# Prompt attention loop: order of the probability transposes, their copies and the value products within a step

A Trainium2 kernel in raw Bass, reviewed for correctness before it was run.

## The reference

~~~python
import functools
import jax, jax.numpy as jnp
from jax import lax
import numpy as np
D_MODEL = 1024
BATCH = 1
SEQ = 512
DEPTH = 2
DEC_BATCH = 8
DEC_SEQ = 4
PAST_LEN = 2048
PAGE_SIZE = 128
HEAD_DIM = 64
N_HEADS_A = 6
D_A = N_HEADS_A * HEAD_DIM
D_B = 384
N_BLOCKS_B = 6
BLOCK_B = D_B // N_BLOCKS_B
N_HEADS_C = 4
DK_C = 64
DV_C = 64
D_C = N_HEADS_C * DV_C
D_MIX = D_A + D_B + D_C
DILATED_CONFIGS = ((128, 1), (512, 4), (2048, 16))
MAX_WINDOW = 2048
LOCAL_BLK = 128
CONV_W = 4
LRU_C = 8.0
MLSTM_CHUNK = 128
D_FF = 2816
D_PLE = 256
EPS = 1e-6
NEG = -1e30
SPLIT_SIZES = (D_A, D_A, D_A, D_B, D_B, D_C, D_C, D_C, D_C, N_HEADS_C, N_HEADS_C)
SPLIT_IDX = tuple(int(s) for s in np.cumsum(SPLIT_SIZES)[:-1])
N_IN = int(sum(SPLIT_SIZES))
kernel_name = "hybrid_dilated_rglru_mlstm_step"
def _rms(x, g):
    xf = x.astype(jnp.float32)
    y = xf * lax.rsqrt(jnp.mean(jnp.square(xf), axis=-1, keepdims=True) + EPS)
    return (y * g.astype(jnp.float32)).astype(x.dtype)
def _swiglu(x, wg, wu, wd):
    return (jax.nn.silu(x @ wg) * (x @ wu)) @ wd
def _dilated_prompt(q, k, v, window, dil):
    B, S, H, Dh = q.shape
    L = S // dil
    nb = -(-L // LOCAL_BLK)
    Lp = nb * LOCAL_BLK
    n_back = window // dil
    def to_blocks(t):
        t = t.reshape(B, L, dil, H, Dh)
        t = jnp.pad(t, ((0, 0), (0, Lp - L), (0, 0), (0, 0), (0, 0)))
        return t.reshape(B, nb, LOCAL_BLK, dil, H, Dh)
    def with_prev(t):
        prev = jnp.pad(t, ((0, 0), (1, 0), (0, 0), (0, 0), (0, 0), (0, 0)))[:, :nb]
        return jnp.concatenate([prev, t], axis=2)
    qb = to_blocks(q)
    kb = with_prev(to_blocks(k))
    vb = with_prev(to_blocks(v))
    s = jnp.einsum('bnqrhd,bnkrhd->bnrhqk', qb, kb).astype(jnp.float32) * (Dh ** -0.5)
    qi = jnp.arange(LOCAL_BLK)[:, None]
    ki = jnp.arange(2 * LOCAL_BLK)[None, :]
    dist = LOCAL_BLK + qi - ki
    band = (dist >= 0) & (dist <= n_back)
    not_first = jnp.arange(nb)[:, None, None] > 0
    valid = band[None] & (not_first | (ki >= LOCAL_BLK)[None])
    valid = valid[None, :, None, None]
    s = jnp.where(valid, s, NEG)
    m = jnp.max(s, axis=-1)
    p = jnp.where(valid, jnp.exp(s - m[..., None]), 0.0)
    den = jnp.sum(p, axis=-1)
    num = jnp.einsum('bnrhqk,bnkrhd->bnqrhd', p, vb.astype(jnp.float32))
    num = num.reshape(B, Lp, dil, H, Dh)[:, :L].reshape(B, S, H, Dh)
    def stat(t):
        return jnp.transpose(t, (0, 1, 4, 2, 3)).reshape(B, Lp, dil, H)[:, :L].reshape(B, S, H)
    return num, stat(m), stat(den)
def _dilated_sample(q, kc, vc, window, dil):
    B, T, H, Dh = q.shape
    W = kc.shape[1] - T
    n = window // dil + 1
    idx = W + jnp.arange(T)[:, None] - dil * jnp.arange(n)[None, :]
    valid = (idx >= 0)[None, :, None, :]
    flat = jnp.maximum(idx, 0).reshape(-1)
    kg = jnp.take(kc, flat, axis=1).reshape(B, T, n, H, Dh)
    vg = jnp.take(vc, flat, axis=1).reshape(B, T, n, H, Dh)
    s = jnp.einsum('bthd,btnhd->bthn', q, kg).astype(jnp.float32) * (Dh ** -0.5)
    s = jnp.where(valid, s, NEG)
    m = jnp.max(s, axis=-1)
    p = jnp.where(valid, jnp.exp(s - m[..., None]), 0.0)
    den = jnp.sum(p, axis=-1)
    num = jnp.einsum('bthn,btnhd->bthd', p, vg.astype(jnp.float32))
    return num, m, den
def _combine(parts):
    M = functools.reduce(jnp.maximum, [m for _, m, _ in parts])
    num = sum(nm * jnp.exp(m - M)[..., None] for nm, m, _ in parts)
    den = sum(d * jnp.exp(m - M) for _, m, d in parts)
    return num / den[..., None]
def _lin_op(left, right):
    a1, b1 = left
    a2, b2 = right
    return a1 * a2, a2 * b1 + b2
def _rglru(xb, conv_buf, h0, w):
    B, T, _ = xb.shape
    xp = jnp.concatenate([conv_buf.astype(xb.dtype), xb], axis=1)
    xc = w['conv_b'] + sum(xp[:, j:j + T] * w['conv_w'][j] for j in range(CONV_W))
    new_buf = xp[:, T:]
    xr = xc.reshape(B, T, N_BLOCKS_B, BLOCK_B)
    r = jax.nn.sigmoid(jnp.einsum('btnc,ncd->btnd', xr, w['w_rg_a']).reshape(B, T, D_B) + w['b_rg_a'])
    i = jax.nn.sigmoid(jnp.einsum('btnc,ncd->btnd', xr, w['w_rg_x']).reshape(B, T, D_B) + w['b_rg_x'])
    log_a = -LRU_C * r.astype(jnp.float32) * jax.nn.softplus(-w['lru_lambda'].astype(jnp.float32))
    a = jnp.exp(log_a)
    b = jnp.sqrt(-jnp.expm1(2.0 * log_a)) * (i * xc).astype(jnp.float32)
    b = b.at[:, 0].add(a[:, 0] * h0.astype(jnp.float32))
    _, h = lax.associative_scan(_lin_op, (a, b), axis=1)
    return h, h[:, -1], new_buf
def _mlstm_chunk(carry, inp):
    C, n, m = carry
    q, k, v, ig, lf = inp
    L = q.shape[1]
    b = jnp.cumsum(lf, axis=1)
    Dm = b[:, :, None, :] - b[:, None, :, :] + ig[:, None, :, :]
    causal = jnp.tril(jnp.ones((L, L), dtype=bool))[None, :, :, None]
    Dm = jnp.where(causal, Dm, NEG)
    inter = b + m[:, None, :]
    mt = jnp.maximum(inter, jnp.max(Dm, axis=2))
    Wt = jnp.exp(Dm - mt[:, :, None, :])
    wi = jnp.exp(inter - mt)
    A = Wt * jnp.einsum('bthd,bshd->btsh', q, k)
    num = jnp.einsum('btsh,bshd->bthd', A, v) + wi[..., None] * jnp.einsum('bthk,bhkv->bthv', q, C)
    den = jnp.sum(A, axis=2) + wi * jnp.einsum('bthk,bhk->bth', q, n)
    h = num / jnp.maximum(jnp.abs(den), jnp.exp(-mt))[..., None]
    m_new = mt[:, -1]
    ws = jnp.exp(b[:, -1:] - b + ig - m_new[:, None])
    wc = jnp.exp(b[:, -1] + m - m_new)
    C_new = wc[..., None, None] * C + jnp.einsum('bsh,bshk,bshv->bhkv', ws, k, v)
    n_new = wc[..., None] * n + jnp.einsum('bsh,bshk->bhk', ws, k)
    return (C_new, n_new, m_new), h
def _mlstm(q, k, v, ig, lf, C0, n0, m0):
    B, T = q.shape[:2]
    chunk = MLSTM_CHUNK if T % MLSTM_CHUNK == 0 else T
    nc = T // chunk
    def split(t):
        t = t.astype(jnp.float32)
        return jnp.moveaxis(t.reshape((B, nc, chunk) + t.shape[2:]), 1, 0)
    xs = (split(q), split(k), split(v), split(ig), split(lf))
    (C, n, m), h = lax.scan(_mlstm_chunk, (C0, n0, m0), xs)
    h = jnp.moveaxis(h, 0, 1).reshape(B, T, N_HEADS_C, DV_C)
    return h, C, n, m
def _token_mixing(u, w, cache):
    B, T, _ = u.shape
    z = u @ w['w_in']
    qa, ka, va, xb, gb, qc, kc, vc, oc, ic, fc = jnp.split(z, SPLIT_IDX, axis=-1)
    qa = qa.reshape(B, T, N_HEADS_A, HEAD_DIM)
    ka = ka.reshape(B, T, N_HEADS_A, HEAD_DIM)
    va = va.reshape(B, T, N_HEADS_A, HEAD_DIM)
    if cache is None:
        parts = [_dilated_prompt(qa, ka, va, wd, dl) for wd, dl in DILATED_CONFIGS]
        keep = min(MAX_WINDOW, T)
        new_k, new_v = ka[:, T - keep:], va[:, T - keep:]
        conv_buf = jnp.zeros((B, CONV_W - 1, D_B), u.dtype)
        h0 = jnp.zeros((B, D_B), jnp.float32)
        C0 = jnp.zeros((B, N_HEADS_C, DK_C, DV_C), jnp.float32)
        n0 = jnp.zeros((B, N_HEADS_C, DK_C), jnp.float32)
        m0 = jnp.zeros((B, N_HEADS_C), jnp.float32)
    else:
        k_cache, v_cache, conv_buf, h0, C0, n0, m0 = cache
        kcat = jnp.concatenate([k_cache.astype(ka.dtype), ka], axis=1)
        vcat = jnp.concatenate([v_cache.astype(va.dtype), va], axis=1)
        parts = [_dilated_sample(qa, kcat, vcat, wd, dl) for wd, dl in DILATED_CONFIGS]
        new_k, new_v = ka, va
    ya = _rms(_combine(parts).reshape(B, T, D_A).astype(u.dtype), w['g_out_a'])
    hb, hT, new_buf = _rglru(xb, conv_buf, h0, w)
    yb = _rms(jax.nn.gelu(gb) * hb.astype(u.dtype), w['g_out_b'])
    qc = qc.reshape(B, T, N_HEADS_C, DK_C)
    kc = kc.reshape(B, T, N_HEADS_C, DK_C) * (DK_C ** -0.5)
    vc = vc.reshape(B, T, N_HEADS_C, DV_C)
    igc = ic.astype(jnp.float32) + w['b_mlstm_i'].astype(jnp.float32)
    lfc = jax.nn.log_sigmoid(fc.astype(jnp.float32) + w['b_mlstm_f'].astype(jnp.float32))
    hc, C1, n1, m1 = _mlstm(qc, kc, vc, igc, lfc, C0.astype(jnp.float32),
                            n0.astype(jnp.float32), m0.astype(jnp.float32))
    hc = jax.nn.sigmoid(oc).reshape(B, T, N_HEADS_C, DV_C) * hc.astype(u.dtype)
    yc = _rms(hc, w['g_out_c'].reshape(N_HEADS_C, DV_C)).reshape(B, T, D_C)
    y = jnp.concatenate([ya, yb, yc], axis=-1) @ w['w_out']
    return y, (new_k, new_v, new_buf, hT, C1, n1, m1)
def _layer(x, pe, w, cache):
    f1 = _swiglu(_rms(x, w['g_f1_pre']), w['w_f1_gate'], w['w_f1_up'], w['w_f1_down'])
    x = x + 0.5 * _rms(f1, w['g_f1_post'])
    ymix, st = _token_mixing(_rms(x, w['g_mix_pre']), w, cache)
    x = x + _rms(ymix, w['g_mix_post'])
    f2 = _swiglu(_rms(x, w['g_f2_pre']), w['w_f2_gate'], w['w_f2_up'], w['w_f2_down'])
    x = x + 0.5 * _rms(f2, w['g_f2_post'])
    gate = jax.nn.sigmoid(_rms(x, w['g_ple_pre']) @ w['w_ple_gate'])
    x = x + _rms(gate * (pe.astype(x.dtype) @ w['w_ple_proj']), w['g_ple_post'])
    return x, st
def setup_inputs(seed: int = 0) -> dict:
    key = jax.random.key(seed)
    keys = iter(jax.random.split(key, 64))
    f32 = jnp.float32
    def nrm(shape, scale):
        return jax.random.normal(next(keys), shape, f32) * scale
    def gain(shape):
        return 1.0 + nrm(shape, 0.02)
    W_BUF = min(MAX_WINDOW, PAST_LEN)
    u = jax.random.uniform(next(keys), (DEPTH, D_B), f32, minval=0.9, maxval=0.999)
    s = u ** (1.0 / LRU_C)
    lam = jnp.log(s) - jnp.log1p(-s)
    return {
        'x_prompt': nrm((BATCH, SEQ, D_MODEL), 1.0),
        'x_sample': nrm((DEC_BATCH, DEC_SEQ, D_MODEL), 1.0),
        'cache_k': nrm((DEPTH, DEC_BATCH, W_BUF, N_HEADS_A, HEAD_DIM), 1.0),
        'cache_v': nrm((DEPTH, DEC_BATCH, W_BUF, N_HEADS_A, HEAD_DIM), 1.0),
        'state_conv': nrm((DEPTH, DEC_BATCH, CONV_W - 1, D_B), 1.0),
        'state_h': nrm((DEPTH, DEC_BATCH, D_B), 0.5),
        'state_C': nrm((DEPTH, DEC_BATCH, N_HEADS_C, DK_C, DV_C), 0.3),
        'state_n': nrm((DEPTH, DEC_BATCH, N_HEADS_C, DK_C), 0.3),
        'state_m': nrm((DEPTH, DEC_BATCH, N_HEADS_C), 1.0),
        'p_prompt': nrm((DEPTH, BATCH, SEQ, D_PLE), 1.0),
        'p_sample': nrm((DEPTH, DEC_BATCH, DEC_SEQ, D_PLE), 1.0),
        'g_f1_pre': gain((DEPTH, D_MODEL)),
        'w_f1_gate': nrm((DEPTH, D_MODEL, D_FF), D_MODEL ** -0.5),
        'w_f1_up': nrm((DEPTH, D_MODEL, D_FF), D_MODEL ** -0.5),
        'w_f1_down': nrm((DEPTH, D_FF, D_MODEL), D_FF ** -0.5),
        'g_f1_post': gain((DEPTH, D_MODEL)),
        'g_mix_pre': gain((DEPTH, D_MODEL)),
        'w_in': nrm((DEPTH, D_MODEL, N_IN), D_MODEL ** -0.5),
        'conv_w': nrm((DEPTH, CONV_W, D_B), CONV_W ** -0.5),
        'conv_b': nrm((DEPTH, D_B), 0.01),
        'w_rg_a': nrm((DEPTH, N_BLOCKS_B, BLOCK_B, BLOCK_B), BLOCK_B ** -0.5),
        'b_rg_a': nrm((DEPTH, D_B), 0.01),
        'w_rg_x': nrm((DEPTH, N_BLOCKS_B, BLOCK_B, BLOCK_B), BLOCK_B ** -0.5),
        'b_rg_x': nrm((DEPTH, D_B), 0.01),
        'lru_lambda': lam,
        'b_mlstm_i': nrm((DEPTH, N_HEADS_C), 0.1),
        'b_mlstm_f': jnp.linspace(3.0, 6.0, N_HEADS_C, dtype=f32)[None] + nrm((DEPTH, N_HEADS_C), 0.1),
        'g_out_a': gain((DEPTH, D_A)),
        'g_out_b': gain((DEPTH, D_B)),
        'g_out_c': gain((DEPTH, D_C)),
        'w_out': nrm((DEPTH, D_MIX, D_MODEL), D_MIX ** -0.5),
        'g_mix_post': gain((DEPTH, D_MODEL)),
        'g_f2_pre': gain((DEPTH, D_MODEL)),
        'w_f2_gate': nrm((DEPTH, D_MODEL, D_FF), D_MODEL ** -0.5),
        'w_f2_up': nrm((DEPTH, D_MODEL, D_FF), D_MODEL ** -0.5),
        'w_f2_down': nrm((DEPTH, D_FF, D_MODEL), D_FF ** -0.5),
        'g_f2_post': gain((DEPTH, D_MODEL)),
        'g_ple_pre': gain((DEPTH, D_MODEL)),
        'w_ple_gate': nrm((DEPTH, D_MODEL, D_MODEL), D_MODEL ** -0.5),
        'w_ple_proj': nrm((DEPTH, D_PLE, D_MODEL), D_PLE ** -0.5),
        'g_ple_post': gain((DEPTH, D_MODEL)),
    }
def reference(x_prompt, x_sample, cache_k, cache_v, state_conv, state_h, state_C, state_n, state_m,
              p_prompt, p_sample, g_f1_pre, w_f1_gate, w_f1_up, w_f1_down, g_f1_post, g_mix_pre,
              w_in, conv_w, conv_b, w_rg_a, b_rg_a, w_rg_x, b_rg_x, lru_lambda, b_mlstm_i, b_mlstm_f,
              g_out_a, g_out_b, g_out_c, w_out, g_mix_post, g_f2_pre, w_f2_gate, w_f2_up, w_f2_down,
              g_f2_post, g_ple_pre, w_ple_gate, w_ple_proj, g_ple_post):
    xp, xs = x_prompt, x_sample
    sp = [[] for _ in range(7)]
    ss = [[] for _ in range(7)]
    for i in range(DEPTH):
        w = dict(
            g_f1_pre=g_f1_pre[i], w_f1_gate=w_f1_gate[i], w_f1_up=w_f1_up[i], w_f1_down=w_f1_down[i],
            g_f1_post=g_f1_post[i], g_mix_pre=g_mix_pre[i], w_in=w_in[i], conv_w=conv_w[i],
            conv_b=conv_b[i], w_rg_a=w_rg_a[i], b_rg_a=b_rg_a[i], w_rg_x=w_rg_x[i], b_rg_x=b_rg_x[i],
            lru_lambda=lru_lambda[i], b_mlstm_i=b_mlstm_i[i], b_mlstm_f=b_mlstm_f[i],
            g_out_a=g_out_a[i], g_out_b=g_out_b[i], g_out_c=g_out_c[i], w_out=w_out[i],
            g_mix_post=g_mix_post[i], g_f2_pre=g_f2_pre[i], w_f2_gate=w_f2_gate[i],
            w_f2_up=w_f2_up[i], w_f2_down=w_f2_down[i], g_f2_post=g_f2_post[i],
            g_ple_pre=g_ple_pre[i], w_ple_gate=w_ple_gate[i], w_ple_proj=w_ple_proj[i],
            g_ple_post=g_ple_post[i])
        xp, st_p = _layer(xp, p_prompt[i], w, None)
        cache_i = (cache_k[i], cache_v[i], state_conv[i], state_h[i], state_C[i], state_n[i], state_m[i])
        xs, st_s = _layer(xs, p_sample[i], w, cache_i)
        for j in range(7):
            sp[j].append(st_p[j])
            ss[j].append(st_s[j])
    k_prompt, v_prompt, conv_prompt, h_prompt, C_prompt, n_prompt, m_prompt = [jnp.stack(a) for a in sp]
    k_sample, v_sample, conv_sample, h_sample, C_sample, n_sample, m_sample = [jnp.stack(a) for a in ss]
    return (xp, xs, k_prompt, v_prompt, k_sample, v_sample, conv_prompt, conv_sample,
            h_prompt, h_sample, C_prompt, C_sample, n_prompt, n_sample, m_prompt, m_sample)
_drawn_inputs = setup_inputs
def setup_inputs(seed=0):
    import zlib
    import numpy as np
    out = dict(_drawn_inputs(seed))
    spreads = {}
    factors = {'g_f1_post': 2.974,
     'b_rg_a': 24.224,
     'b_rg_x': 8.0,
     'g_out_a': 18.238,
     'g_out_b': 16.651,
     'g_out_c': 21.08,
     'g_mix_post': 3.218,
     'g_f2_pre': 5.156,
     'g_f2_post': 7.713,
     'g_ple_pre': 25.114,
     'g_ple_post': 11.722}
    for name, (base, spread) in spreads.items():
        noise = np.random.default_rng([zlib.crc32(name.encode()), seed]).standard_normal(out[name].shape)
        drawn = base * np.exp(spread * noise) if base else spread * noise
        out[name] = __import__('jax').numpy.asarray(drawn.astype(out[name].dtype))
    for name, factor in factors.items():
        out[name] = (out[name] * factor).astype(out[name].dtype)
    return out
~~~

## The kernel before

This version passed the check below.

Parts that the change does not touch are left out, as marked.

~~~python
import numpy as np
from contextlib import ExitStack
import concourse.bass as bass
from concourse import mybir
F32 = mybir.dt.float32
F32R = mybir.dt.float32r
ALU = mybir.AluOpType
ACT = mybir.ActivationFunctionType
EXP_LN = "natural_log_exp_and_others"
P = 128
DEPTH, D, SEQ, NB, NT = 2, 1024, 512, 8, 4
TOK = SEQ + NB * NT
HALF = TOK // 2
DFF, HD, HA, HC, DB, DPLE = 2816, 64, 6, 4, 384, 256
KT = D // P
FT = DFF // P
W_BUF = 2048
KEYS = 512 + 384
KEYS_NEW = 16
KS = KEYS + KEYS_NEW
EPS = 1e-6
NEG = -1e30
LOW = -3.0e38
SCALE = HD ** -0.5
ZXB, ZGB, ZGATE, ZQC, ZKC, ZVC, ZOC, ZQ, ZK, ZV, NZ = 0, 3, 6, 7, 9, 11, 13, 15, 18, 21, 24
Z_ORDER = (*range(ZXB, ZQC), ZOC, ZOC + 1, *range(ZQC, ZOC), *range(ZV, NZ), *range(ZK, ZV), *range(ZQ, ZK))
E_TURN, E_ROWS, E_MEM = 15, 16, 18
C_UP, C_DOWN, C_IN, C_OUT, C_PJ, C_PG = 2 * FT, 3 * KT, NZ, KT, 2, KT
CH_F1 = 0
CH_D1 = CH_F1 + C_UP
CH_IN = CH_D1 + C_DOWN
CH_OUT = CH_IN + C_IN
CH_F2 = CH_OUT + C_OUT
CH_D2 = CH_F2 + C_UP
CH_PJ = CH_D2 + C_DOWN
CH_PG = CH_PJ + C_PJ
CHUNKS = CH_PG + C_PG
DOWN_BLOCKS = (8, 7, 7)
C_OA = KT // 2
X_F1, X_D1, X_IN, X_OB = CH_F1, CH_D1, CH_IN, CH_OUT
X_OA = X_OB + KT
X_F2 = X_OA + C_OA
X_D2 = X_F2 + C_UP
X_PJ = X_D2 + C_DOWN
X_PG = X_PJ + C_PJ
X_ALL = X_PG + C_PG
A_BLOCKS = DB // P
B_BLOCKS = KT - A_BLOCKS
(G_F1PRE, G_F1POST, G_MIXPRE, G_MIXPOST, G_F2PRE, G_F2POST, G_PLEPRE, G_PLEPOST) = range(0, 64, 8)
CONV_W, CONV_B, B_RA, B_RX, LAM, G_A, G_B, G_C, B_I, B_F, NPAR = 64, 76, 79, 82, 85, 88, 91, 94, 96, 97, 98
D_HALF1, D_HALF2, D_SPNEG, D_SPPOS, ND = 0, 8, 16, 19, 22
K_ID, K_ONE, K_BLK = 0, 128, 256
K_PADD, K_PMUL = 384, 896
K_SADD = 1408
K_SMUL = K_SADD + KS
K_SELH = K_SMUL + KS
K_SEL2 = K_SELH + 512
K_RST = K_SEL2 + 256
RING = 4
NCONST = K_RST + TOK
CON = K_SADD - SEQ
S_CP, S_CS, S_HP, S_HS, NSB = 0, 9, 81, 84, 108
GELU_1 = 2.0 * (2.0 / np.pi) ** 0.5
GELU_3 = GELU_1 * 0.044715
PAIRS = 12
STEPS_A = 15
S_KA, S_KB, S_MAX, S_SUM, S_TURN = (2, 5), (3, 7), (3, 7), (4, 8), (5, 11)
S_VA, S_VB, S_COPY, S_OUT = (8, 12), (10, 13), (10, 13), (11, 14)
KV_HALF = 3 * KEYS // 2
N_F1, N_MIX, N_OUT, N_F2, N_PLE = 0, 2 * KT, 4 * KT, 5 * KT, 7 * KT
TAIL = (1, 4, 1, 1)
SQ_AT = [sum(KT + n for n in TAIL[:m]) for m in range(5)]
ADD_AT = [sum(KT - 3 + n for n in TAIL[:m]) for m in range(5)]
TAIL_AT = [sum(TAIL[:m]) for m in range(5)]
# ... lines 75 to 80 left out
EARLY = ((3, ZGB, ZXB), (4, ZGB + 1, ZXB + 1), (5, ZGB + 2, ZXB + 2), (6, ZVC, ZKC), (7, ZVC + 1, ZKC + 1))
Y_TILES = (ZGATE, ZQC, ZQC + 1, ZOC, ZOC + 1)
FILL_STEP, FILL_END = 3, 12
LINKS_ACT, LINKS_DVE, LINKS_POOL, LINKS_PE = 17, 59, 1, 0
# ... lines 85 to 101 left out
def build(nc, I, O):
    x_in, weights, par, rgw, consts, pe_in = I["x"], I["weights"], I["par"], I["rgw"], I["consts"], I["pe"]
    ctx = ExitStack()
    with ctx:
# ... lines 106 to 192 left out
        counts, _, _ = place("counts", [P, SEQ], at=a_xh)
        ptp = [place(f"ptp_{i}", [P, 2, 4, P], at=a)[0] for i, a in enumerate((a_e, a_sq))]
        ps_, _, _ = place("psm", [P, KS], at=a_r)
        ge, _, e = place("ge", [P, 3, TOK], at=a_sq)
# ... lines 197 to 199 left out
        psum = ctx.enter_context(nc.psum_tensor("psum", [P, 8, 512], F32))
# ... lines 201 to 204 left out
        Y_FF, Y_Z = ([v[:, k] for k in range(KT)] for v in (y_ff, y_z))
        Y_OUT = [xl_y[:, k] for k in range(3)] + [z2[:, k] for k in Y_TILES]
# ... lines 207 to 213 left out
        def signal(name, per_layer, unit=1):
            return Signal(ctx.enter_context(nc.semaphore(name)), per_layer, unit)
# ... lines 216 to 304 left out
        ml_ready = signal("mask_logs_ready", 1)
        s_done = signal("scores_done", PAIRS)
        rm_ready = signal("row_max_found", 24)
        mx_ready = signal("row_max_ready", 24)
        e_ready = signal("exp_ready", 24)
        ri_ready = signal("row_sum_inverse_ready", 24)
        p_done = signal("probs_ready", 24)
        pt_done = signal("probs_transposed", 24)
        pt_ready = signal("probs_token_major", 24)
        o_done = signal("attention_out_done", PAIRS)
        o_ready = signal("attention_out_ready", PAIRS)
        smx_ready = signal("sample_row_max_ready", 2)
        se_ready = signal("sample_exp_ready", 2)
# ... lines 318 to 419 left out
        def _(pe):
# ... lines 421 to 470 left out
            def gate_up(L, s):
                G = L * X_ALL + (X_F1, X_F2)[s]
# ... lines 473 to 529 left out
            def mix_tensor(pe, L):
                G = L * X_ALL + X_IN
# ... lines 532 to 676 left out
                def fill(u, bank):
                    d, h = u // 2, u % 2
                    G = L * X_ALL + X_OB + d
# ... lines 680 to 691 left out
                def scores(j):
# ... lines 693 to 700 left out
                    ins.then_inc(s_done.sem, 1)
                def turn(j):
                    if j == 0:
                        pe.wait_ge(tm_ready.sem, tm_ready.at(L, 11))
                    for u in (2 * j, 2 * j + 1):
                        pe.wait_ge(p_done.sem, p_done.at(L, u + 1))
                        if j:
                            pe.wait_ge(pt_ready.sem, pt_ready.at(L, u - 1))
                        for kb in range(j % 4 + 1):
                            ins = pe.transpose(psum[:, 4 + u % 2, kb * P:(kb + 1) * P],
                                               pp[:, u % 4, kb * P:(kb + 1) * P], ident)
                        ins.then_inc(pt_done.sem, 1)
                def values(j):
                    c, qb = j // 4, j % 4
                    pe.wait_ge(pt_ready.sem, pt_ready.at(L, 2 * j + 2))
                    if j:
                        pe.wait_ge(o_ready.sem, o_ready.at(L, j))
                    for kb in range(qb + 1):
                        for p, r in enumerate(half_rows):
                            h = 2 * c + p
                            ins = pe.matmul(psum[r, 6, 0:P], vt[:, kb, h * HD:(h + 1) * HD],
                                            ptp[j % 2][:, p, kb, :], start=(kb == 0), stop=(kb == qb))
                    ins.then_inc(o_done.sem, 1)
                cut = KS // 2
                def key_rows(half):
                    pieces = []
                    for c in range(3):
                        for k0, k1 in ((0, cut), (cut, KEYS)):
                            lo_, hi_ = max(k0, KV_HALF * half - c * KEYS), min(k1, KV_HALF * (half + 1) - c * KEYS)
                            if lo_ < hi_:
                                pieces.append((c, lo_, hi_, 2 + k0 // cut, lo_ - k0))
                    return pieces
                def sample_scores(g, half):
                    if half == 0 and g:
                        pe.wait_ge(spt_ready.sem, spt_ready.at(L, 2))
                    if half == 0 and g == 0:
                        pe.wait_ge(q_ready.sem, q_ready.at(L, 1))
                    for j in range(4):
                        pe.wait_ge(kv_loaded[half][j].sem, kv_loaded[half][j].at(L, g + 1))
                    pe.nop(nofuse=True)
                    for c, k0, k1, bank, o in key_rows(half):
                        at = c * KEYS + k0 - half * KV_HALF
                        for j in range(4):
                            ins = pe.matmul(psum[32 * j:32 * j + 32, bank, o:o + k1 - k0], qbd[:, 4 * g + j, c, :],
                                            kv[:, half, j, at:at + k1 - k0], start=(c == 0), stop=(c == 2))
                    if half:
                        for c in range(3):
                            new = z[:, ZK + c, SEQ + KEYS_NEW * g:SEQ + KEYS_NEW * (g + 1)]
                            for j in range(4):
                                ins = pe.matmul(psum[32 * j:32 * j + 32, 3, KEYS - cut:KS - cut],
                                                qbd[:, 4 * g + j, c, :], new, start=(c == 0), stop=(c == 2))
                    ins.then_inc(kv_used.sem, 1)
                def sample_turn(g):
                    pe.wait_ge(sp_done.sem, sp_done.at(L, g + 1))
                    if g:
                        pe.wait_ge(so_ready.sem, so_ready.at(L, 1))
                    for q in range(2):
                        for kb in range(4 * q, 4 * q + 4):
                            n = P if kb < 7 else KEYS_NEW
                            ins = pe.transpose(psum[0:n, 2 + q, kb % 4 * P:(kb % 4 + 1) * P],
                                               ps_[:, kb * P:kb * P + n], ident)
                        ins.then_inc(spt_done.sem, 1)
                def sample_values(g, half):
                    if half == 0:
                        pe.wait_ge(spt_ready.sem, spt_ready.at(L, 2 * g + 2))
                        pe.wait_ge(smx_ready.sem, smx_ready.at(L, 2))
                    for j in range(4):
                        pe.wait_ge(kv_loaded[half][j].sem, kv_loaded[half][j].at(L, g + 3))
                    pe.nop(nofuse=True)
                    for kb in range(7):
                        lo_, hi_ = max(kb * 384, half * KV_HALF), min((kb + 1) * 384, (half + 1) * KV_HALF)
                        if lo_ >= hi_:
                            continue
                        for j in range(4):
                            rr = slice(32 * j, 32 * j + 32)
                            ins = pe.matmul(psum[rr, 2, lo_ - kb * 384:hi_ - kb * 384], pts[:, kb, rr],
                                            kv[:, half, j, lo_ - half * KV_HALF:hi_ - half * KV_HALF],
                                            start=(kb == 0), stop=False)
                    if half:
                        for j in range(4):
                            rr = slice(32 * j, 32 * j + 32)
                            ins = pe.matmul(psum[rr, 2, 0:384], pts[0:KEYS_NEW, 7, rr], vs[:, g, :],
                                            start=False, stop=True)
                    ins.then_inc(kv_used.sem, 1)
                def sample_out(g):
                    pe.wait_ge(so_copied.sem, so_copied.at(L, g + 1))
                    for c in range(3):
                        ins = pe.transpose(psum[:, 3, c * P:(c + 1) * P], so[:, c * P:(c + 1) * P], ident)
                    ins.then_inc(so_turned.sem, 1)
                for i in range(STEPS_A):
                    if i < PAIRS:
                        scores(i)
                    if i == 0:
                        for n in range(6):
                            turn_v(n)
                    if i == 1:
                        pe.wait_ge(tm_ready.sem, tm_ready.at(L, 11))
                        for c, t in enumerate((T(1), T(3))):
                            group_mean(t, blk, [z2[:, ZQC + c]], 4 + c)
                    if i == 2:
                        pe.wait_ge(gr_ready.sem, gr_ready.at(L, 3))
                    if 2 <= i < PAIRS + 2:
                        values(i - 2)
                    if i >= FILL_STEP:
                        fill(i - FILL_STEP, 7)
                    if 1 <= i < PAIRS + 1:
                        turn(i - 1)
                    for g in range(2):
                        if i == S_OUT[g]:
                            sample_out(g)
                    for g in range(2):
                        if i == S_TURN[g]:
                            sample_turn(g)
                    for g in range(2):
                        if i == S_KA[g]:
                            sample_scores(g, 0)
                        if i == S_KB[g]:
                            sample_scores(g, 1)
                        if i == S_VA[g]:
                            sample_values(g, 0)
                        if i == S_VB[g]:
                            sample_values(g, 1)
                pe.wait_ge(o_ready.sem, o_ready.at(L, PAIRS))
                pe.wait_ge(so_ready.sem, so_ready.at(L, 2))
                fill(FILL_END, 7)
                group_mean(T(0), ones, [xh_sq[:, k] for k in range(3)], 6)
                for u in range(FILL_END + 1, 2 * KT):
                    fill(u, 7 - (u - FILL_END))
                pe.wait_ge(gr_ready.sem, gr_ready.at(L, 4))
            def out_a(L):
                G = L * X_ALL + X_OA
                n = N_OUT + B_BLOCKS
                def done(ins, d):
                    ins.then_inc((used if d % 2 else part_done).sem, 1)
                for k in range(A_BLOCKS):
                    pe.wait_ge(nl_ready.sem, nl_ready.at(L, n + k + 1))
                    for t in range(3):
                        if k == 0:
                            pe.wait_ge(lo.sem, G + t // 2 + 1)
                            if t == 2:
                                pe.wait_ge(fill_ready.sem, fill_ready.at(L, 2 * KT))
                        ins = block3(t, G + t // 2, t % 2 * A_BLOCKS + k, xh[:, k], xl[:, k], k == 0, k == A_BLOCKS - 1)
                        if k == A_BLOCKS - 1:
                            done(ins, t)
                pe.wait_ge(lo.sem, G + 2)
                for k in range(A_BLOCKS):
                    ins = block3(3, G + 1, A_BLOCKS + k, xh[:, k], xl[:, k], k == 0, k == A_BLOCKS - 1)
                done(ins, 3)
                for h in range(2):
                    for d in range(4, KT):
                        if h == 0:
                            pe.wait_ge(lo.sem, G + d // 2 + 1)
                            pe.wait_ge(y_ready.sem, y_ready.at(L, tile_count(1, d - 4, 0)))
                        for k in range(A_BLOCKS):
                            ins = half_block(d % 4, G + d // 2, d % 2 * A_BLOCKS + k, xh[:, k], xl[:, k], h, k == 0,
                                             k == A_BLOCKS - 1)
                        if h:
                            done(ins, d)
                        else:
                            ins.then_inc(tail_done.sem, 1)
                        if h and d == 5:
                            y_mean_square(L, 1, 0)
                y_mean_square(L, 1, 1)
            for L in range(DEPTH):
                steps = Steps(pe, pe_steps, L)
                G = L * X_ALL
                gate_up(L, 0)
                down(L, 0)
                first_tiles(L, N_MIX, G + X_IN, 1, 0)
                for e in range(4, E_TURN):
                    pe.wait_ge(z_ready.sem, z_ready.at(L, e - 3 if e < 7 else e - 2))
                    n = 2 * e - 15
                    tile((e - 4) % 3, G + X_IN + e, (lambda: recurrent_gate(L, n)) if 8 <= e <= 10 else None)
                    if 7 <= e <= 9:
                        recurrent_gate(L, n + 1)
                mix_tensor(pe, L)
                out_a(L)
                gate_up(L, 1)
                down(L, 1)
                pe.wait_ge(p_ready.sem, p_ready.at(L, 2))
                for d in range(KT):
                    c = G + X_PJ + d // 4
                    pe.wait_ge(lo.sem, c + 1)
                    if d < 3:
                        pe.wait_ge(y_ready.sem, y_ready.at(L, tile_count(2, 5 + d, 1)))
                    else:
                        pe.wait_ge(pj_ready.sem, pj_ready.at(L, d - 2))
                    for k in range(2):
                        ins = block3(1 + d % 3, c, d % 4 * 2 + k, ph[:, k], pl[:, k], k == 0, k == 1)
                    ins.then_inc((used if d % 4 == 3 else pj_done).sem, 1)
                    if d == 1:
                        y_mean_square(L, 2, 1)
                pe.wait_ge(pj_ready.sem, pj_ready.at(L, KT))
                first_tiles(L, N_PLE, G + X_PG, 3)
                for d in range(4, KT):
                    pe.wait_ge(pg_ready.sem, pg_ready.at(L, d - 3))
                    if d < KT - 1:
                        tile(d % 4, G + X_PG + d)
                pe.wait_ge(lo.sem, G + X_PG + KT)
                for h in range(2):
                    for k in range(KT):
                        ins = half_block(3, G + X_PG + KT - 1, k, xh[:, k], xl[:, k], h, k == 0, k == KT - 1)
                    ins.then_inc((used if h else tail_done).sem, 1)
                y_mean_square(L, 3, 0)
                y_mean_square(L, 3, 1)
                steps.end()
        @block.scalar
        def _(act):
            def split(G):
# ... lines 910 to 914 left out
                n = width(G)
                act.copy(wh[:, G % RING, 0:n], raw[:, G % 2, 0:n]).then_inc(hi.sem, 1)
            def square(L, m, k, src, h=None):
                if k >= 2:
# ... lines 919 to 938 left out
            def gate_up(L, s):
                G = L * X_ALL + (X_F1, X_F2)[s]
# ... lines 941 to 943 left out
                for f in range(FT):
# ... lines 945 to 948 left out
                    act.wait_ge(h_ready.sem, h_ready.at(L, t + 1))
                    act.copy(hh[:, f], act_out[:, f % 2]).then_inc(hh_ready.sem, 1)
                    if f < FT - 1:
                        split(G + 2 * f + 6)
# ... lines 953 to 963 left out
            def out_a(L):
                G = L * X_ALL + X_OA
# ... lines 966 to 988 left out
            def early_hi(L, n):
                act.wait_ge(n_ready.sem, n_ready.at(L, n + 1))
                act.copy(zr[:, EARLY[n][2]], z2[:, EARLY[n][1]]).then_inc(nh_ready.sem, 1)
            def recurrent_sigmoid(L, n):
                j, i = n // 2, n % 2
                act.wait_ge(rg_done.sem, rg_done.at(L, n + 1))
                b_ = pc2[:, L, (B_RA, B_RX)[i] + j:(B_RA, B_RX)[i] + j + 1]
                act.activation(gt[:, j, i, :].rearrange("p (h n) -> p h n", h=2), T(3),
                               ACT.Sigmoid, bias=b_).then_inc(rg_ready.sem, 1)
            def recurrent_scalar(L, step):
                if step == 0:
                    act.wait_ge(ge_in.sem, ge_in.at(L, 1))
                    act.activation(ge[:], ge[:], ACT.Sigmoid).then_inc(ge_out.sem, 1)
                elif step == 1:
                    act.wait_ge(dc_ready.sem, 1)
                    act.wait_ge(rg_ready.sem, rg_ready.at(L, 6))
                    for j in range(3):
                        ins = act.activation(bv[:, j, :], gt[:, j, 0, :], ACT.Tanh,
                                             scale=dc2[:, L, D_SPPOS + j:D_SPPOS + j + 1])
                    ins.then_inc(ab_ready.sem, 1)
                elif step == 2:
                    for j in range(3):
                        ins = act.activation(av[:, j, :], gt[:, j, 0, :], ACT.Exp,
                                             scale=dc2[:, L, D_SPNEG + j:D_SPNEG + j + 1])
                    ins.then_inc(ab_ready.sem, 1)
                elif step == 4:
                    act.wait_ge(bb_ready.sem, bb_ready.at(L, 1))
                    act.activation(bv[:], gt[:, :, 0, :], ACT.Sqrt).then_inc(bs_ready.sem, 1)
            def mix_scalar(L):
                G = L * X_ALL + X_IN
                def spread_exp(t):
                    n = P if t < 4 else 32
                    act.wait_ge(gb_done.sem, gb_done.at(L, t + 1))
                    if t:
                        act.wait_ge(kw_ready.sem, kw_ready.at(L, t))
                    for h in range(HC):
                        ins = act.activation(wt[0:n, h, 0:n], psum[0:n, 2, h * P:h * P + n], ACT.Exp,
                                             scale=-1.0, bias=gc[0:n, t, h:h + 1])
                    ins.then_inc(we_ready.sem, 1)
                for e in range(1, 8):
                    split(G + e + RING)
                recurrent_sigmoid(L, 0)
                recurrent_sigmoid(L, 1)
                recurrent_scalar(L, 0)
                split(G + 8 + RING)
                recurrent_sigmoid(L, 2)
                recurrent_sigmoid(L, 3)
                split(G + 9 + RING)
                recurrent_sigmoid(L, 4)
                act.wait_ge(z_ready.sem, z_ready.at(L, 9))
                act.activation(z[:, ZOC:ZOC + 2, :], z[:, ZOC:ZOC + 2, :], ACT.Sigmoid).then_inc(oc_ready.sem, 1)
                recurrent_sigmoid(L, 5)
                recurrent_scalar(L, 1)
                split(G + 10 + RING)
                recurrent_scalar(L, 2)
                split(G + 11 + RING)
                recurrent_scalar(L, 4)
                split(G + 12 + RING)
                act.preload_act_table_set(EXP_LN)
                split(G + 13 + RING)
                act.wait_ge(fb_ready.sem, fb_ready.at(L, 1))
                steps.link(act.activation(dw[:], dw[:], ACT.Exp, scale=-1.0))
                act.activation(dw[:], dw[:], ACT.Ln, bias=1.0).then_inc(fe_ready.sem, 1)
                split(G + 14 + RING)
                for t in range(5):
                    r = slice(0, P) if t < 4 else slice(0, 32)
                    act.wait_ge(tm_done.sem, tm_done.at(L, t + 1))
                    act.mul(kc[r, t, :], psum[r, 4 + t % 4, 0:256], SCALE)
                    act.copy(va[r, t, :, 0:HD],
                             psum[r, 4 + t % 4, 256:512].rearrange("p (h d) -> p h d", h=HC)).then_inc(tm_ready.sem, 1)
                split(G + 15 + RING)
                split(G + 16 + RING)
                split(G + 17 + RING)
                for w, dst in enumerate((wi, em)):
                    for c in range(2):
                        act.wait_ge(wb_done.sem, wb_done.at(L, 2 * w + c + 1))
                        act.activation(dst[:, c, :].rearrange("p (h n) -> p h n", h=2), T(2 + c), ACT.Exp,
                                       scale=(1.0, -1.0)[w]).then_inc(wb_ready.sem, 1)
                act.wait_ge(gc_ready.sem, gc_ready.at(L, 1))
                spread_exp(0)
                for t in range(4):
                    spread_exp(t + 1)
                    if t == 2:
                        for n in range(3):
                            early_hi(L, n)
                    split(G + E_MEM + t + RING)
                    if t == 0:
                        act.wait_ge(b_done.sem, b_done.at(L, 1))
                        for k in range(3):
                            act.activation(z2[:, ZXB + k], z2[:, ZGB + k], ACT.Square).then_inc(gs_ready.sem, 1)
                    if t == 1:
                        group_rstd(L, 1, acc[:], T(0), DB)
                split(G + E_MEM + 4 + RING)
                act.wait_ge(used.sem, used.at(L, X_OB))
                for n in range(6):
                    act.wait_ge(tm_done.sem, tm_done.at(L, 6 + n))
                    b = 4 + (5 + n) % 4
                    if n < 4:
                        act.copy(vt[:, n, :], psum[:, b, 0:384]).then_inc(tm_ready.sem, 1)
                    else:
                        act.copy(vs[:, n - 4, :], psum[0:KEYS_NEW, b, 0:384]).then_inc(tm_ready.sem, 1)
                G = L * X_ALL + X_OB
                split(G + 3)
                act.wait_ge(c_done.sem, c_done.at(L, 1))
                for c in range(2):
                    act.activation(z2[:, ZQC + c], z2[:, ZVC + c], ACT.Square).then_inc(gs_ready.sem, 1)
                for i in range(STEPS_A):
                    if i < PAIRS:
                        n = (i % 4 + 1) * P
                        for u in (2 * i, 2 * i + 1):
                            act.wait_ge(mx_ready.sem, mx_ready.at(L, u + 1))
                            act.activation(pp[:, u % 4, 0:n], pp[:, u % 4, 0:n], ACT.Exp, scale=SCALE,
                                           bias=stat[:, u % 4, 1:2],
                                           accum_out=stat[:, u % 4, 2:3]).then_inc(e_ready.sem, 1)
                    if i == 1:
                        for c in range(2):
                            group_rstd(L, 2 + c, z2[:, ZOC + c], T(1 + 2 * c), HD)
                    if i == 2:
                        for c in range(2):
                            early_hi(L, 3 + c)
                    if i >= FILL_STEP:
                        u = i - FILL_STEP
                        d, h = u // 2, u % 2
                        if h:
                            act.wait_ge(used.sem, used.at(L, X_OB + d + 1))
                        else:
                            act.wait_ge(fill_done.sem, fill_done.at(L, d + 1))
                        act.copy(Y_OUT[d][:, h, :], psum[:, 7, 0:HALF]).then_inc(fill_ready.sem, 1)
                        if h and d < 5:
                            split(G + d + RING)
                    if 1 <= i < PAIRS + 1:
                        j = i - 1
                        n = j % 4 + 1
                        if j >= 2:
                            act.wait_ge(o_done.sem, o_done.at(L, j - 1))
                        for p in range(2):
                            u = 2 * j + p
                            act.wait_ge(pt_done.sem, pt_done.at(L, u + 1))
                            act.copy(ptp[j % 2][:, p, 0:n, :],
                                     psum[:, 4 + p, 0:n * P].rearrange("p (k n) -> p k n", n=P)) \
                               .then_inc(pt_ready.sem, 1)
                    if i == 0:
                        act.wait_ge(mk_ready.sem, mk_ready.at(L, 1))
                        act.activation(sample_counts[:], sample_counts[:], ACT.Ln).then_inc(ml_ready.sem, 1)
                    for g in range(2):
                        if i == S_MAX[g]:
                            act.wait_ge(smx_ready.sem, smx_ready.at(L, g + 1))
                            act.activation(ps_[:, :], ps_[:, :], ACT.Exp, scale=SCALE, bias=stat[:, 4, 1:2],
                                           accum_out=stat[:, 4, 2:3]).then_inc(se_ready.sem, 1)
                        if i == S_TURN[g]:
                            for q in range(2):
                                act.wait_ge(spt_done.sem, spt_done.at(L, 2 * g + q + 1))
                                if g:
                                    act.wait_ge(kv_used.sem, kv_used.at(L, 6))
                                src = psum[:, 2 + q, :].rearrange("p (k n) -> p k n", n=P)
                                if q == 0:
                                    act.copy(pts[:, 0:4, :], src).then_inc(spt_ready.sem, 1)
                                else:
                                    act.copy(pts[:, 4:7, :], src[:, 0:3, :])
                                    act.copy(pts[0:KEYS_NEW, 7, :], src[0:KEYS_NEW, 3, :]).then_inc(spt_ready.sem, 1)
                act.wait_ge(o_ready.sem, o_ready.at(L, PAIRS))
                act.wait_ge(so_ready.sem, so_ready.at(L, 2))
                act.wait_ge(sc_stored.sem, sc_stored.at(L, 3))
                for k in range(3):
                    act.activation(xh_sq[:, k], z2[:, ZV + k], ACT.Square).then_inc(gs_ready.sem, 1)
                split(G + KT + 1)
                group_rstd(L, 4, gr[:], T(0), DB)
                for k in range(A_BLOCKS):
                    act.wait_ge(n_ready.sem, n_ready.at(L, B_BLOCKS + k + 1))
                    act.copy(xh[:, k], act_out[:, k % 2]).then_inc(nh_ready.sem, 1)
                split(G + KT + 2)
                split(G + KT + 3)
            def first_x():
                for h in range(2):
                    for k in range(KT):
                        if h == 0:
                            act.wait_ge(x_loaded[k // 2].sem, 16)
                        x_hi(0, 0, k, h)
                    split(2 + h)
            act.preload_act_table_set(EXP_LN)
            act.wait_ge(par_loaded.sem, 16)
            split(0)
            split(1)
            act.wait_ge(lam_ready.sem, 1)
            act.activation(sp[:, :, 1, :], sp[:, :, 0, :], ACT.Exp, scale=-1.0).then_inc(lam_exp.sem, 1)
            for L in range(DEPTH):
                steps = Steps(act, act_steps, L)
                G = L * X_ALL
                if L == 0:
                    first_x()
                gate_up(L, 0)
                if L == 0:
                    act.wait_ge(counts_ready.sem, 1)
                    act.activation(counts[:], counts[:], ACT.Ln).then_inc(counts_log.sem, 1)
                c = G + X_D1
                out_tiles(L, 0, Y_FF, c)
                half_square(L, 0, KT - 1, Y_FF, 0)
                post_rstd(L, 0, 0)
                split(c + 21 + RING)
                enter(L, 1, L, 0, 0, [0])
                split(c + 22 + RING)
                enter(L, 1, L, 0, 0, range(1, 4))
                half_square(L, 0, KT - 1, Y_FF, 1)
                enter(L, 1, L, 0, 0, [4, 5])
                post_rstd(L, 0, 1)
                enter(L, 1, L, 0, 0, [6, 7])
                split(c + 23 + RING)
                enter(L, 1, L, 0, 1, range(KT))
                split(G + X_IN + 4)
                pre_rstd(L, 1)
                mix_scalar(L)
                out_a(L)
                gate_up(L, 1)
                act.wait_ge(pe_loaded.sem, pe_loaded.at(L, 1))
                act.wait_ge(hl_ready.sem, hl_ready.at(L, 2 * FT))
                act.copy(ph[:], pe_raw[:]).then_inc(p_ready.sem, 1)
                c = G + X_D2
                out_tiles(L, 2, Y_FF, c)
                def embedding(d):
                    if d % 4 == 3:
                        act.wait_ge(used.sem, used.at(L, X_PJ + d // 4 + 1))
                    else:
                        act.wait_ge(pj_done.sem, pj_done.at(L, d - d // 4 + 1))
                    act.copy(y_z[:, d], T(1 + d % 3)).then_inc(pj_ready.sem, 1)
                    if d % 4 == 3:
                        split(G + X_PJ + d // 4 + RING)
                half_square(L, 2, KT - 1, Y_FF, 0)
                post_rstd(L, 2, 0)
                split(c + 21 + RING)
                enter(L, 3, L, 2, 0, [0])
                split(c + 22 + RING)
                enter(L, 3, L, 2, 0, range(1, 4))
                half_square(L, 2, KT - 1, Y_FF, 1)
                embedding(0)
                split(c + 23 + RING)
                embedding(1)
                enter(L, 3, L, 2, 0, [4])
                embedding(2)
                post_rstd(L, 2, 1)
                enter(L, 3, L, 2, 0, [5])
                for d in range(3, KT):
# ... lines 1230 to 1265 left out
        def _(ve):
# ... lines 1267 to 1421 left out
            def mix_vector(L):
                link = steps.link
                pc = pc2[:, L]
                E = L * X_ALL + X_IN + RING
# ... lines 1426 to 1640 left out
                for i in range(STEPS_A):
                    if 1 <= i < PAIRS + 1:
                        pair = (2 * i - 2, 2 * i - 1)
                        n = ((i - 1) % 4 + 1) * P
# ... lines 1645 to 1647 left out
                        for u in pair:
                            ve.wait_ge(ri_ready.sem, ri_ready.at(L, u + 1))
                            by_sum(stat[:, u % 4], pp[:, u % 4, 0:n]).then_inc(p_done.sem, 1)
                    if i < PAIRS:
                        n = (i % 4 + 1) * P
                        pair = (2 * i, 2 * i + 1)
                        ve.wait_ge(s_done.sem, s_done.at(L, i + 1))
                        if i >= 2:
                            ve.wait_ge(pt_done.sem, pt_done.at(L, 2 * i - 2))
                        ve.nop(nofuse=True)
                        for u in pair:
# ... lines 1659 to 1682 left out
                    if i == 2:
                        for c in range(2):
                            early_lo(L, 3 + c)
                        weight_lo(L * X_ALL + X_OB + 3)
                    if 2 <= i < PAIRS + 2:
                        j = i - 2
                        ve.wait_ge(o_done.sem, o_done.at(L, j + 1))
                        ve.tensor_copy(z[:, ZV + j // 4, j % 4 * P:(j % 4 + 1) * P], psum[:, 6, 0:P]) \
                          .then_inc(o_ready.sem, 1)
# ... lines 1692 to 1762 left out
            for L in range(DEPTH):
                steps = Steps(ve, dve_steps, L)
                G = L * X_ALL
# ... lines 1766 to 1968 left out
OUTPUTS = dict(x=(P, KT, 2, HALF), k=(DEPTH, P, 3, TOK), v=(DEPTH, P, 3, TOK), sb=(DEPTH, P, NSB),
               cp=(DEPTH, P, 2, HD + 1), cs=(DEPTH, P, NB, 2, HD + 1), m=(DEPTH, HC, 1 + NB))
def kernel(**inputs):
# ... lines 1972 to 1975 left out
    ins = {n: nc.dram_tensor(f"in_{n}", list(a.shape), F32, kind="ExternalInput").ap() for n, a in arrays.items()}
    outs = {n: nc.dram_tensor(f"out_{n}", list(s), F32, kind="ExternalOutput").ap() for n, s in OUTPUTS.items()}
# ... lines 1978 to 2000 left out
~~~

## The change

The change shortens the software pipeline of the prompt attention by one step. The tensor engine now turns the probabilities of pair i-1 right after the scores of pair i. It then runs one output-projection fill while the scalar engine evacuates the turned tiles, and multiplies by the values of the same pair in the same step. The scalar engine takes the PSUM evacuation first in its step, ahead of the next pair's exponentials, so that `values(i - 1)` finds `ptp` ready.

~~~diff
--- before.py
+++ after.py
@@ -798,14 +798,14 @@
                         for c, t in enumerate((T(1), T(3))):
                             group_mean(t, blk, [z2[:, ZQC + c]], 4 + c)
                     if i == 2:
                         pe.wait_ge(gr_ready.sem, gr_ready.at(L, 3))
-                    if 2 <= i < PAIRS + 2:
-                        values(i - 2)
+                    if 1 <= i < PAIRS + 1:
+                        turn(i - 1)
                     if i >= FILL_STEP:
                         fill(i - FILL_STEP, 7)
                     if 1 <= i < PAIRS + 1:
-                        turn(i - 1)
+                        values(i - 1)
                     for g in range(2):
                         if i == S_OUT[g]:
                             sample_out(g)
                     for g in range(2):
@@ -1092,8 +1092,19 @@
                 act.wait_ge(c_done.sem, c_done.at(L, 1))
                 for c in range(2):
                     act.activation(z2[:, ZQC + c], z2[:, ZVC + c], ACT.Square).then_inc(gs_ready.sem, 1)
                 for i in range(STEPS_A):
+                    if 1 <= i < PAIRS + 1:
+                        j = i - 1
+                        n = j % 4 + 1
+                        if j >= 2:
+                            act.wait_ge(o_done.sem, o_done.at(L, j - 1))
+                        for p in range(2):
+                            u = 2 * j + p
+                            act.wait_ge(pt_done.sem, pt_done.at(L, u + 1))
+                            act.copy(ptp[j % 2][:, p, 0:n, :],
+                                     psum[:, 4 + p, 0:n * P].rearrange("p (k n) -> p k n", n=P)) \
+                               .then_inc(pt_ready.sem, 1)
                     if i < PAIRS:
                         n = (i % 4 + 1) * P
                         for u in (2 * i, 2 * i + 1):
                             act.wait_ge(mx_ready.sem, mx_ready.at(L, u + 1))
@@ -1115,19 +1126,8 @@
                             act.wait_ge(fill_done.sem, fill_done.at(L, d + 1))
                         act.copy(Y_OUT[d][:, h, :], psum[:, 7, 0:HALF]).then_inc(fill_ready.sem, 1)
                         if h and d < 5:
                             split(G + d + RING)
-                    if 1 <= i < PAIRS + 1:
-                        j = i - 1
-                        n = j % 4 + 1
-                        if j >= 2:
-                            act.wait_ge(o_done.sem, o_done.at(L, j - 1))
-                        for p in range(2):
-                            u = 2 * j + p
-                            act.wait_ge(pt_done.sem, pt_done.at(L, u + 1))
-                            act.copy(ptp[j % 2][:, p, 0:n, :],
-                                     psum[:, 4 + p, 0:n * P].rearrange("p (k n) -> p k n", n=P)) \
-                               .then_inc(pt_ready.sem, 1)
                     if i == 0:
                         act.wait_ge(mk_ready.sem, mk_ready.at(L, 1))
                         act.activation(sample_counts[:], sample_counts[:], ACT.Ln).then_inc(ml_ready.sem, 1)
                     for g in range(2):
~~~

## The check

The check is the build for the chip, then a run in the instruction-level simulator with its race detector on. The run must end, and the outputs must be finite and agree with the reference within bounds. The ways it can end:

A. it passes
B. a data race: two accesses to the same memory (SBUF, PSUM or DRAM) that nothing orders, a PSUM bank conflict among them
C. a semaphore race: a wait that different increments can meet, or an increment or clear that is not ordered with a wait and can change what the wait sees
D. deadlock or hang: instructions wait on each other for ever, whether the build finds the cycle, the simulator stops, or the run times out
E. NaN or inf turns up in an output or on the way
F. wrong values: finite, but they differ from the reference by more than the check allows
G. a read of memory that was never written or still holds another tile's data, or an access out of bounds
H. the build refuses the kernel: no space, an operand or instruction that the hardware rules do not allow, or a check of the builder such as low-precision accumulation
I. the chip stops the program with an error

## The review, before the run

**PSUM bank 6 at step 1 (least trust).** `T` and `group_mean` are in the omitted lines, so the banks of `T` are inferred. `T(3)` fills a two-half view, and `T(2 + c)` and `T(3)` are used alongside single banks 4 to 7. The loop gives banks 4 and 5 to `turn`, 6 to `values`, 7 to `fill` and 2 and 3 to the sample path. This fits `T(t)` being banks 2t and 2t+1, so `T(1)` is banks 2 and 3, and `T(3)` is banks 6 and 7.

At i == 1 the tensor engine runs `group_mean(t, blk, [z2[:, ZQC + c]], 4 + c)` into `T(1)` and `T(3)`. The scalar engine reads them in its own step 1 through `group_rstd(L, 2 + c, z2[:, ZOC + c], T(1 + 2 * c), HD)`. The release is `pe.wait_ge(gr_ready.sem, gr_ready.at(L, 3))`, under `if i == 2`. The old first write to bank 6 was `values(0)` at i == 2, behind that wait. The new one is `values(0)` at i == 1, ahead of it.

Its remaining waits do not replace it:
- `pt_ready.at(L, 2)` is met by the two `ptp` copies. The diff moves these to the top of the scalar step, before the pair-1 exponentials and before `group_rstd`.
- The `o_ready` wait is skipped for j = 0.
- `tm_ready.at(L, 11)` concerns the earlier value transposes only.

In the other direction, the scalar read waits for the mean to be produced. Its exponentials wait for `mx_ready` of pair 1, which follows `scores(1)`. Nothing makes it wait for `o_done` 1.

So a write of `psum[r, 6, 0:P]` on both 64-row halves and a scalar read of `T(3)` are unordered. The likely order is write first, because two exponentials and the first `group_rstd` precede the read. The mean squares of tokens 0 to 127 in the second mLSTM tile would then be replaced by attention outputs. Those may be negative, so a logarithm could yield NaN afterwards. The Trainium skill's PSUM page says that a TensorE write and a ScalarE access in one bank and quadrant are not arbitrated. The race detector should stop here first.

**Banks 2, 3 and 7.** `sample_scores` starts at step 2 and `fill` at step 3, both after the `gr_ready` wait. Safe.

**Banks 4 and 5.** `turn(j)` waits for `pt_ready.at(L, u - 1)` before reusing a bank. For u = 2j that means unit 2j-2 has been copied. Safe.

**Bank 6 in later steps.** `values(j)` at step j+1 waits for `o_ready.at(L, j)`, and the vector engine copies pair j-1 in its own step j+1. Safe for j ≥ 1.

**`ptp` reuse.** The copy of pair j waits for `o_done.at(L, j - 1)`, which means `values(j - 2)` has finished with the same `j % 2` buffer. Safe.

**`vt`.** The i == 1 wait for `tm_ready` 11 precedes `values(0)`. Safe.

**Counts.** There are still 12 pairs, 24 `pt_done`, 24 `pt_ready`, 12 `o_done` and 12 `o_ready`. `if 1 <= i < PAIRS + 1` gives each pair once, and no increment changes owner.

**Deadlock.** At step i the scalar copy needs `turn(i-1)`. That needs `p_done`, which the vector engine issues at the head of step i from exponentials of scalar step i-1. `values(i-1)` needs the `o_ready` of vector step i, which needs `scores(i)`, issued earlier, and `o_done` of the previous pair. There is no cycle. `fill` follows `turn` on the tensor engine, and the scalar engine copies in the same order.

**Shapes, dtypes and numerics.** These are unchanged, and the last value product (step 12) is still covered by `o_ready.at(L, PAIRS)` before the final fills reuse banks 6 to 4.

Chances: A 4%, B 88%, C 1%, D 2%, E 2%, F 2%, G 0.5%, H 0.3%, I 0.2%.

Forecast: B.

## The result

The version failed with a data race.

~~~text
PsumBankConflict: PSUM bank conflict (core 0): Activation READ(psum) and the earlier PE WRITE(psum) both use PSUM bank 6, partitions 0-31, and nothing orders them: the earlier instruction is PE instruction #4604 and engine Activation is only synchronized with PE instructions through #4603. Two engines may not access one 2048-byte PSUM bank within the same 32-partition quadrant at the same time, reads included and whether or not their bytes overlap (here partitions 0-63 on PE and 0-127 on Activation): the bank is one single-ported RAM per partition and the hardware does not arbitrate. On trn2 the NEFF runs to completion and NRT reports TRAINIUM_NC_ERROR_TYPE_PSUM_COLLISION (NRT_EXEC_COMPLETED_WITH_ERR, code 1004), a colliding read can return corrupted data and a colliding Activation or DVE write is mostly dropped; measured for every pairing of a PE write, an Activation read or write and a DVE read or write in one block, clean across quadrants and across banks. Order the two with a semaphore wait, or put them on different banks. (neuron-cc's scheduler fences such pairs, in a pass concourse does not run; Tile serializes the accesses to each PSUM bank.)
Prior Instruction I-4145 :  PE Matmult wait:S[probs_token_major]>=2 out=[dt.float32@psum_set+3072:[[4096, 64], [1, 128]]] in=[dt.float32@ptp_0_119_set:[[1024, 128], [1, 128]], dt.float32@vt_111_set:[[1536, 128], [1, 64]]] start_tensor_calc=True stop_tensor_calc=True tile_size=(128, 64) tile_position=(0, 0) 
Current Instruction I-13899 : ACT Activation wait:S[group_mean_done]>=3 out=[dt.float32@z_70_set+7616:[[13056, 128], [1, 544]]] in=[dt.float32@psum_set+3072:[[4096, 128], [512, 2], [1, 272]], 0.000001, 0.015625, 0] func=ActivationFunctionType.Ln  update:S[scalar_steps]++1
~~~

## The repair

A later version passed the same check. Against the failing version:

~~~diff
--- before.py
+++ after.py
@@ -791,25 +791,25 @@
                     if i < PAIRS:
                         scores(i)
                     if i == 0:
                         for n in range(6):
                             turn_v(n)
                     if i == 1:
                         pe.wait_ge(tm_ready.sem, tm_ready.at(L, 11))
                         for c, t in enumerate((T(1), T(3))):
                             group_mean(t, blk, [z2[:, ZQC + c]], 4 + c)
-                    if i == 2:
-                        pe.wait_ge(gr_ready.sem, gr_ready.at(L, 3))
                     if 1 <= i < PAIRS + 1:
                         turn(i - 1)
                     if i >= FILL_STEP:
                         fill(i - FILL_STEP, 7)
                     if 1 <= i < PAIRS + 1:
+                        if i == 1:
+                            pe.wait_ge(gr_ready.sem, gr_ready.at(L, 3))
                         values(i - 1)
                     for g in range(2):
                         if i == S_OUT[g]:
                             sample_out(g)
                     for g in range(2):
                         if i == S_TURN[g]:
                             sample_turn(g)
                     for g in range(2):
                         if i == S_KA[g]:
~~~

## Which parts matter

Each of these was run through the same check:

- only the part of the repair at lines 800 to 801 (from `if i == 2:`) of the failing version: failed with a data race, as before
- only the part of the repair at lines 807 to 807 (from `values(i - 1)`) of the failing version: passed the check

## Why

**The fault.** In the version before, the first write of attention outputs to PSUM bank 6 was `values(0)` at step 2. It stood directly below `if i == 2:` and `pe.wait_ge(gr_ready.sem, gr_ready.at(L, 3))`. The change moved the call to `if 1 <= i < PAIRS + 1:` with `values(i - 1)`, so `values(0)` now runs at step 1. The wait stayed at step 2, one step behind the write it protected.

At step 1 the tensor engine also writes the group means into `T(1)` and `T(3)` through `group_mean(t, blk, [z2[:, ZQC + c]], 4 + c)`. The scalar engine reads them in its own step 1 through `group_rstd(L, 2 + c, z2[:, ZOC + c], T(1 + 2 * c), HD)`.

**Matching the message.**
- The read is `psum_set+3072:[[4096, 128], [512, 2], [1, 272]]`. 3072 is 6 × 512, so the view covers the first 272 columns of banks 6 and 7, which is `T(3)`. The factor 0.015625 is 1/64, that is 1/HD.
- The output offset 7616 is 14 × 544, which is tile `ZOC + 1`. This is the Ln of `group_rstd` for c = 1.
- The write has `out=[dt.float32@psum_set+3072:[[4096, 64], [1, 128]]]`, which is `psum[r, 6, 0:P]` on rows 0–63. It reads `ptp_0` and `vt`. It has both start and stop set, so `qb` is 0, and it waits for `probs_token_major` to reach 2. It is the first product of `values(0)`.

**Why nothing orders them.** The waits printed ahead of `values(0)` at step 1 are `pt_ready.at(L, 2)`, the earlier `tm_ready.at(L, 11)` and the `p_done` waits of `turn(0)`, which go back to the exponentials of scalar step 0. The `o_ready` wait is skipped for j = 0. The diff moved the two copies that raise `pt_ready` to the top of the scalar step, ahead of `group_rstd`, so `pt_ready` says nothing about the read. In the other direction, the Ln waits for `group_mean_done`, and the copies ahead of it wait for `pt_done` of `turn(0)`; both increments precede `values(0)` in tensor order. The tool says the same: Activation is synchronized only through PE instruction #4603, and the write is #4604.

By the printed order, both moves contribute. With the old scalar order, the `pt_ready` increments of step 1 came after `group_rstd` in the scalar stream, so that wait would have carried some order. Whether the tensor move alone would pass was not run.

**The repair.** It adds `if i == 1:` with `pe.wait_ge(gr_ready.sem, gr_ready.at(L, 3))` directly before `values(i - 1)`. That part alone passed. Removing the step-2 wait alone failed as before, so the removal is tidying. Once the wait stands at step 1, every later tensor write follows it in program order, including `sample_scores` on banks 2 and 3 from step 2.

This is a cure and not a silencing, because the write now waits for the readers of the means to finish. It cannot close a cycle in the lines printed. The scalar step-1 work ahead of that release needs `turn(0)`, `scores(1)` and the group means, and all three stand before the new wait in tensor order.

**Not settled.** The body of `group_rstd`, where `gr_ready` is presumably raised, is not printed. Nor did any run show whether the values would have come out wrong in the simulator, since the detector stopped first.

## On a chip

It could do harm on the chip: the Trainium skill's PSUM page says a TensorE write and a ScalarE read in one bank and quadrant are not arbitrated, and that the run ends with status 1004 while colliding reads mostly return wrong data. Even without an overlap in time, a `values(0)` write that lands before the read replaces the mean squares in columns 0 to 127 of bank 6, which follows from the code. How often the two would meet on hardware was not measured for this kernel.

## The review in hindsight

The review named the fault and the letter. The deciding step was to ask what the wait under `if i == 2` had protected: "The old first write to bank 6 was `values(0)` at i == 2, behind that wait. The new one is `values(0)` at i == 1, ahead of it."

It then closed each substitute in turn. `pt_ready` is raised before `group_rstd` in the new scalar order, `o_ready` is skipped for j = 0, and `tm_ready` belongs to the value transposes.

The bank numbers of `T(3)` were inferred from the banks used elsewhere and marked as such. The message confirms them with offset 3072 and two runs of 272. The message says nothing about `T(1)`.

The review noted that the diff moves the copies ahead of `group_rstd`. It did not say outright that this second move took away an order the old scalar sequence would have given, but the conclusion rests on the new order, which it did state.

## What to carry to other kernels

When a call moves to an earlier step of a software pipeline, list the waits that stood above it in the old position and check that each still precedes it; a wait tied to a literal step number does not move along. Follow the bank as well as the tensor: here the mean scratch and the attention output shared bank 6 under different names. When the other engine's order changes too, check again what each remaining semaphore still proves, because an increment moved ahead of a read no longer covers that read.
